# Output-projection RMS norm tail: last square moved to the Scalar engine, one-matmul sum, and per-bank waits into the gate projection

A Trainium2 kernel in raw Bass, reviewed for correctness before it was run.

## The reference

~~~python
import jax, jax.numpy as jnp
from jax import lax
import numpy as np
D_MODEL = 2048
BATCH = 1
SEQ = 256
DEPTH = 1
DEC_BATCH = 8
DEC_SEQ = 8
PAST_LEN = 2048
PAGE_SIZE = 128
E_A = D_MODEL // 2
HA = 4
DA = E_A // HA
CHUNK = 128
HB = 4
E_B = D_MODEL // 2
DV = E_B // HB
DK = DV // 2
K_B = HB * DK
GATE_RANK = 16
GATE_TAU = 16.0
GLA_CHUNK = 16
PLE_DIM = 256
EPS = 1e-6
SPLIT_SIZES = (E_A, E_A, E_A, K_B, K_B, E_B, E_B, GATE_RANK, D_MODEL, D_MODEL)
N_IN = sum(SPLIT_SIZES)
kernel_name = "hybrid_gmlp_gla_gated_merge_step"
def rms_norm(x, g):
    xf = x.astype(jnp.float32)
    y = xf * lax.rsqrt(jnp.mean(xf * xf, axis=-1, keepdims=True) + EPS)
    return (y * g.astype(jnp.float32)).astype(x.dtype)
def split_cols(t):
    outs, off = [], 0
    for s in SPLIT_SIZES:
        outs.append(t[..., off:off + s])
        off += s
    return outs
def chunk_spatial_gate(u, v, w_s, b_s):
    B, L, _ = v.shape
    n_c = -(-L // CHUNK)
    pad = n_c * CHUNK - L
    vp = jnp.pad(v, ((0, 0), (0, pad), (0, 0))).reshape(B, n_c, CHUNK, HA, DA)
    mask = jnp.tril(jnp.ones((CHUNK, CHUNK), dtype=bool))
    w = jnp.where(mask[None], w_s, jnp.zeros((), w_s.dtype))
    s = jnp.einsum('gts,bcsgd->bctgd', w, vp) + b_s.T[None, None, :, :, None]
    s = s.reshape(B, n_c * CHUNK, E_A)[:, :L]
    return u * s
def gla(q, k, v, log_a, s0):
    B, L = q.shape[:2]
    n_c = -(-L // GLA_CHUNK)
    pad = n_c * GLA_CHUNK - L
    def blocks(t):
        t = jnp.pad(t, ((0, 0), (0, pad), (0, 0), (0, 0)))
        return t.reshape(B, n_c, GLA_CHUNK, HB, t.shape[-1]).transpose(1, 0, 3, 2, 4)
    qc, kc, vc, ac = blocks(q), blocks(k), blocks(v), blocks(log_a)
    mask = jnp.tril(jnp.ones((GLA_CHUNK, GLA_CHUNK), dtype=bool))
    def step(S, inp):
        qb, kb, vb, ab = inp
        qb = qb.astype(jnp.float32)
        kb = kb.astype(jnp.float32)
        vb = vb.astype(jnp.float32)
        b = jnp.cumsum(ab.astype(jnp.float32), axis=-2)
        q_t = qb * jnp.exp(b)
        k_t = kb * jnp.exp(-b)
        att = jnp.where(mask, jnp.einsum('bhtd,bhsd->bhts', q_t, k_t), 0.0)
        o = jnp.einsum('bhts,bhsv->bhtv', att, vb) + jnp.einsum('bhtd,bhdv->bhtv', q_t, S)
        b_last = b[..., -1:, :]
        k_d = kb * jnp.exp(b_last - b)
        S = jnp.exp(b_last[..., 0, :])[..., None] * S + jnp.einsum('bhsd,bhsv->bhdv', k_d, vb)
        return S, o
    S, o = lax.scan(step, s0.astype(jnp.float32), (qc, kc, vc, ac))
    o = o.transpose(1, 0, 3, 2, 4).reshape(B, n_c * GLA_CHUNK, HB, DV)[:, :L]
    return o.astype(v.dtype), S.astype(s0.dtype)
def layer(x, p, s0, g_pre, w_in, g_v, w_s, b_s, w_a2, b_a, g_o, w_pa, w_pb, w_o, g_post, w_pg, w_pe):
    B, L, _ = x.shape
    xn = rms_norm(x, g_pre)
    u_a, v_a, z_a, q_b, k_b, v_b, z_b, a_lr, m_a, m_b = split_cols(xn @ w_in)
    v_a = rms_norm(v_a, g_v)
    y_a = chunk_spatial_gate(u_a, v_a, w_s, b_s) * jax.nn.silu(z_a)
    log_a = jax.nn.log_sigmoid((a_lr @ w_a2 + b_a).astype(jnp.float32)) / GATE_TAU
    q = q_b.reshape(B, L, HB, DK) * (DK ** -0.5)
    k = k_b.reshape(B, L, HB, DK)
    v = v_b.reshape(B, L, HB, DV)
    o, s_new = gla(q, k, v, log_a.reshape(B, L, HB, DK), s0)
    y_b = rms_norm(o, g_o).reshape(B, L, E_B) * jax.nn.silu(z_b)
    m = jax.nn.sigmoid(m_a) * (y_a @ w_pa) + jax.nn.sigmoid(m_b) * (y_b @ w_pb)
    h = x + rms_norm(m @ w_o, g_post)
    h = h + jax.nn.sigmoid(h @ w_pg) * (p @ w_pe)
    return h, s_new, v_a
def setup_inputs(seed: int = 0) -> dict:
    key = jax.random.key(seed)
    ks = jax.random.split(key, 20)
    f32 = jnp.float32
    nrm = lambda k, shape, scale: jax.random.normal(k, shape, f32) * scale
    return {
        "x_prompt": nrm(ks[0], (BATCH, SEQ, D_MODEL), 1.0),
        "x_sample": nrm(ks[1], (DEC_BATCH, DEC_SEQ, D_MODEL), 1.0),
        "p_prompt": nrm(ks[2], (DEPTH, BATCH, SEQ, PLE_DIM), 1.0),
        "p_sample": nrm(ks[3], (DEPTH, DEC_BATCH, DEC_SEQ, PLE_DIM), 1.0),
        "state_gla": nrm(ks[4], (DEPTH, DEC_BATCH, HB, DK, DV), 0.5),
        "g_pre": 1.0 + nrm(ks[5], (DEPTH, D_MODEL), 0.05),
        "w_in": nrm(ks[6], (DEPTH, D_MODEL, N_IN), D_MODEL ** -0.5),
        "g_v": 1.0 + nrm(ks[7], (DEPTH, E_A), 0.05),
        "w_s": nrm(ks[8], (DEPTH, HA, CHUNK, CHUNK), CHUNK ** -0.5),
        "b_s": 1.0 + nrm(ks[9], (DEPTH, HA, CHUNK), 0.1),
        "w_a2": nrm(ks[10], (DEPTH, GATE_RANK, K_B), GATE_RANK ** -0.5),
        "b_a": nrm(ks[11], (DEPTH, K_B), 0.1),
        "g_o": 1.0 + nrm(ks[12], (DEPTH, HB, DV), 0.05),
        "w_pa": nrm(ks[13], (DEPTH, E_A, D_MODEL), E_A ** -0.5),
        "w_pb": nrm(ks[14], (DEPTH, E_B, D_MODEL), E_B ** -0.5),
        "w_o": nrm(ks[15], (DEPTH, D_MODEL, D_MODEL), D_MODEL ** -0.5),
        "g_post": 1.0 + nrm(ks[16], (DEPTH, D_MODEL), 0.05),
        "w_pg": nrm(ks[17], (DEPTH, D_MODEL, D_MODEL), D_MODEL ** -0.5),
        "w_pe": nrm(ks[18], (DEPTH, PLE_DIM, D_MODEL), PLE_DIM ** -0.5),
    }
def reference(x_prompt, x_sample, p_prompt, p_sample, state_gla, g_pre, w_in, g_v, w_s, b_s,
              w_a2, b_a, g_o, w_pa, w_pb, w_o, g_post, w_pg, w_pe):
    hp, hs = x_prompt, x_sample
    sp_list, ss_list, cv_list = [], [], []
    for i in range(DEPTH):
        wts = (g_pre[i], w_in[i], g_v[i], w_s[i], b_s[i], w_a2[i], b_a[i], g_o[i],
               w_pa[i], w_pb[i], w_o[i], g_post[i], w_pg[i], w_pe[i])
        s0_prompt = jnp.zeros((hp.shape[0], HB, DK, DV), hp.dtype)
        hp, s_p, _ = layer(hp, p_prompt[i], s0_prompt, *wts)
        hs, s_s, v_s = layer(hs, p_sample[i], state_gla[i], *wts)
        sp_list.append(s_p)
        ss_list.append(s_s)
        cv_list.append(v_s)
    state_gla_prompt = jnp.stack(sp_list)
    state_gla_sample = jnp.stack(ss_list)
    chunk_v_sample = jnp.stack(cv_list)
    return (hp, hs, state_gla_prompt, state_gla_sample, chunk_v_sample)
_drawn_inputs = setup_inputs
def setup_inputs(seed=0):
    import zlib
    import numpy as np
    out = dict(_drawn_inputs(seed))
    spreads = {}
    factors = {}
    for name, (base, spread) in spreads.items():
        noise = np.random.default_rng([zlib.crc32(name.encode()), seed]).standard_normal(out[name].shape)
        drawn = base * np.exp(spread * noise) if base else spread * noise
        out[name] = __import__('jax').numpy.asarray(drawn.astype(out[name].dtype))
    for name, factor in factors.items():
        out[name] = (out[name] * factor).astype(out[name].dtype)
    return out
~~~

## The kernel before

This version passed the check below.

Parts that the change does not touch are left out, as marked.

~~~python
from contextlib import ExitStack, contextmanager
import concourse.bass as bass
import numpy as np
from concourse import mybir
F32, F32R, I32 = mybir.dt.float32, mybir.dt.float32r, mybir.dt.int32
ACT = mybir.ActivationFunctionType
ALU = mybir.AluOpType
P = 128
D = 2048
SEQ, CHUNK = 256, 128
DEC_B, DEC_L = 8, 8
DEC = DEC_B * DEC_L
T = SEQ + DEC
EA = EB = D // 2
HA, HB = 4, 4
WAVE = 4
DV, DK = EB // HB, EB // HB // 2
RANK, TAU, EPS = 16, 16.0, 1e-6
PLE = 256
KX = D // P
KE = EA // P
UK = 8
BLK = 32
NBLK = SEQ // BLK
MID = BLK // 2 - 1
GRP = BLK // DEC_L
S_K = 0
S_Q = S_K + HB
S_V = S_Q + HB
S_ZB = S_V + KE
S_VA = S_ZB + KE
S_ZA = S_VA + KE
S_U = S_ZA + KE
S_GATE = S_U + KE
S_WO = S_GATE + 3 * KX
S_PE = S_WO + KX
S_PG = S_PE + 2
STEPS = S_PG + KX
UNITS = 2 * STEPS
C_GPRE, C_GV, C_GO, C_BA, C_GPOST, C_PARAMS = 0, KX, KX + KE, KX + 2 * KE, KX + 2 * KE + HB, 2 * KX + 2 * KE + HB
C_ID, C_ONE, C_ATT, C_ATS, C_RESET = 0, P, 2 * P, 3 * P, 3 * P + DEC
C_CONSTS = C_RESET + T
class Tally:
    def __init__(self, sem, value=0):
        self.sem, self.base, self.k = sem, value, 0
    @property
    def value(self):
        return self.base + self.k
    def up(self, ins):
        ins.then_inc(self.sem, 1)
        self.k += 1
    def next(self, eng, n=1):
        self.k += n
        eng.wait_ge(self.sem, self.value)
@contextmanager
def repeat(eng, n, per):
    starts = {t: t.value for t in per}
    with eng.Fori(0, n) as i:
# ... lines 59 to 65 left out
def build(nc, A, O):
    ctx = ExitStack()
    with ctx:
        XC = 8
        XB = KX // XC
        def sem(name):
            return ctx.enter_context(nc.semaphore(name))
        KB = 1024
        start = -(-nc.sbuf_base // 64) * 64
        SMALL = 19 * KB + 256
        total = 188 * KB + SMALL
        ctx.enter_context(nc.sbuf_tensor("arena", [P, (total + start - nc.sbuf_base + 3) // 4 + 1], F32))
# ... lines 78 to 81 left out
        TB = T * 4
# ... lines 83 to 167 left out
        bank = [ctx.enter_context(nc.psum_tensor(f"bank{b}", [P, 512], F32)) for b in range(8)]
        VT_STEPS = {S_V + 5: (0, 4), S_V + 7: (4, 2), S_ZB: (6, 2), S_ZB + 2: (8, 4), S_ZB + 3: (12, 7), S_ZB + 4: (19, 7),
                    S_ZB + 5: (26, 6)}
        OP_BANKS = ((6, 7), (2, 3))
        PE_BANKS = ((4, 5, 6, 7), (0, 1, 2, 3), (4, 5, 6, 7), (0, 1, 2, 3))
        VAT_STEPS = (0, 0, 0, 0, 4, 4, 4, 4, 0, 3, 5, 5, 3)
        O_NORM = S_ZA + 5
        D64, D128, DDEC = NBLK, NBLK + 4, NBLK + 5
        PG_BANKS = (4, 5, 6, 7)
        Q_BANKS = (6, 7, 0, 1)
        NORM_BANK = 3
        x_loaded = [sem(f"x_loaded{c}") for c in range(XC)]
        x_first, w_first = sem("x_first_loaded"), sem("w_first_loaded")
        x_third, w_third = sem("x_third_loaded"), sem("w_third_loaded")
        hi_half, lo_half = sem("w_half_hi"), sem("w_half_lo")
        par_loaded, consts_loaded, alrw_loaded = sem("par_loaded"), sem("consts_loaded"), sem("alrw_loaded")
        raw_loaded = [sem(f"raw_loaded{q}") for q in range(4)]
        hi_ready = sem("hi_ready")
        lo_ready = sem("lo_ready")
        units_used = sem("units_used")
        acc_read = sem("acc_read")
        alrw_ready = sem("alrw_ready")
        x_rounded, x_split = sem("x_rounded"), sem("x_split")
        alr_done, alr_ready = sem("alr_done"), sem("alr_ready")
        alr_stored, alr_loaded, alr_summed = sem("alr_stored"), sem("alr_loaded"), sem("alr_summed")
        tables_loaded = sem("tables_loaded")
        squared = sem("squared")
        sq_ready = sem("sq_ready")
        o_squared = sem("o_squared")
        sum_done = sem("sum_done")
        var_ready = sem("var_ready")
        r_ready = sem("r_ready")
        r_stored, r_spread = sem("r_heads_stored"), sem("r_o_loaded")
        logits_done = sem("logits_done")
        absneg_ready, softplus_ready = sem("absneg_ready"), sem("softplus_ready")
        spans_ready, exps_ready = sem("spans_ready"), sem("exps_ready")
        gla_in = sem("gla_in")
        att_zeroed, att_done, att_masked = sem("att_zeroed"), sem("att_done"), sem("att_masked")
        att_copied = sem("att_copied")
        kdt_ready = sem("kdt_ready")
        vt_ready = sem("vt_ready")
        kts_ready, vts_ready = sem("kts_ready"), sem("vts_ready")
        parts_hi, parts_lo = sem("parts_rounded"), sem("parts_split")
        rows_stored, rows_loaded = sem("rows_stored"), sem("rows_loaded")
        ps_done, ps_copied = sem("prompt_state_done"), sem("prompt_state_copied")
        op_done, op_copied = sem("o_prompt_done"), sem("o_prompt_copied")
        q_zeroed, q_ready = sem("q_zeroed"), sem("q_among_zeros_ready")
        oq_done, oq_copied = sem("o_old_states_done"), sem("o_old_states_copied")
        kv_done, st_ready = sem("kv_done"), sem("st_ready")
# ... lines 217 to 236 left out
        a_rows = nc.dram_tensor("a_rows", (P // BLK, BLK, T), F32, kind="Internal").ap()
        r_rows = nc.dram_tensor("r_rows", (HB, T), F32, kind="Internal").ap()
        v_rows = nc.dram_tensor("v_rows", (DEC_B, 2, 2, DEC_L, EB), F32, kind="Internal").ap()
        k_rows = nc.dram_tensor("k_rows", (DEC_B, 2, 2, DEC_L, HB * DK), F32, kind="Internal").ap()
        block = ctx.enter_context(nc.Block())
        @block.sync
        def _(sp):
# ... lines 244 to 251 left out
            for k in (2, 3):
                half = slice(WAVE * (k % 2), WAVE * (k % 2) + WAVE)
                sp.dma_start(x_sb[:, k:k + 1, :], A["x_t"][:, k:k + 1, :]).then_inc(x_third if k == 2 else x_loaded[1], 16)
                sp.dma_start(raw[:, 1, half], A["w_units"][1][:, half]).then_inc(w_third if k == 2 else raw_loaded[1], 16)
            for c in range(2, 4):
                load_x(c)
# ... lines 258 to 288 left out
                    store_part(0, n)
                if n in (2, 3):
                    sp.wait_ge(parts_lo, 2)
                    store_part(1, n - 2)
                if 4 <= n < 4 + HB:
                    sp.wait_ge(rows_stored, 16 * 8)
                    load_rows(n - 4)
            with sp.Fori(turn + 3, UNITS // 4) as i:
                for q in range(4):
                    sp.wait_ge(lo_ready, 4 * i + (q - 3))
                    sp.dma_start(raw[:, q], A["w_units"][4 * i + q]).then_inc(raw_loaded[q], 16)
        @block.scalar
        def _(act):
            sig_t, m_full_t, out_t = Tally(sig_done), Tally(m_full), Tally(out_ready)
            def copy_o_prompt(n):
                act.wait_ge(op_done, n + 1)
                for c in range(2):
                    i = 4 * n + 2 * c
                    act.activation(o_sb[:, i:i + 2, 0:SEQ],
                                   bank[OP_BANKS[n][c]][:, :].rearrange("p (i t) -> p i t", i=2), ACT.Copy)\
                       .then_inc(op_copied, 1)
            def split_hi(s, i=None):
                for half in range(2):
                    q = 2 * (s % 2) + half
                    turn = 16 * ((s + 2) // 2 + 1)
                    used = 2 * (s + 2) + half - 3
                    act.wait_ge(raw_loaded[q], turn if i is None else 16 * i + turn)
                    act.wait_ge(units_used, used if i is None else 4 * i + used)
                    act.activation(whi[:, q], raw[:, q], ACT.Copy).then_inc(hi_ready, 1)
            act.dma_start(raw[:, 0, 0:WAVE], A["w_units"][0][:, 0:WAVE]).then_inc(w_first, 16)
            act.dma_start(raw[:, 0, WAVE:UK], A["w_units"][0][:, WAVE:UK]).then_inc(raw_loaded[0], 16)
            act.wait_ge(att_zeroed, 1)
            act.activation(small["warm"][0:1, 1:2], att1[0:1, 0, 0:1], ACT.Copy).then_inc(tables_loaded, 1)
            act.wait_ge(par_loaded, 16)
            for c in range(XC):
                for k in (2 * c, 2 * c + 1):
                    if k == 0:
                        act.wait_ge(x_first, 16)
                    elif k == 2:
                        act.wait_ge(x_third, 16)
                    else:
                        act.wait_ge(x_loaded[c], 16)
                    act.activation(xhi[:, k, :], x_sb[:, k, :], ACT.Copy, scale=col(C_GPRE, k)).then_inc(x_rounded, 1)
                    if k in (0, 2):
# ... lines 333 to 337 left out
                if c > 1:
                    act.wait_ge(raw_loaded[c % 4], 16 * (c // 4 + 1))
                    if c >= 4:
                        act.wait_ge(units_used, c - 3)
                    act.activation(whi[:, c % 4], raw[:, c % 4], ACT.Copy).then_inc(hi_ready, 1)
                act.activation(squares[:, 2 * c:2 * c + 2, :], x_sb[:, 2 * c:2 * c + 2, :], ACT.Square).then_inc(squared, 1)
# ... lines 344 to 371 left out
            def sigmoid(s):
                act.wait_ge(acc_read, s + 1)
                sig_t.up(act.activation(sig[:, s % 2, :], tmp[:, s % 2, :], ACT.Sigmoid))
            def copy_banks(dst, banks, rows, done):
# ... lines 376 to 437 left out
            for b, s in enumerate(range(S_ZA, S_U)):
# ... lines 439 to 443 left out
                if b == 0:
                    act.wait_ge(var_ready, 2)
                    act.activation(tmp[:, 2, 0:DEC + 2], tmp[:, 2, 0:DEC + 2], ACT.Sqrt).then_inc(rv_root, 1)
                    root(2, tmp[0:DEC, 2, DEC + 2:DEC + 3], tmp[0:DEC, 2, DEC + 2:DEC + 3])
                    act.wait_ge(ws_masked, 2)
                    act.wait_ge(rv_root, 1)
                    act.wait_ge(r_ready, 2)
                    for n, dst in enumerate((ws_0, wst)):
                        act.activation(dst[:], wst[:], ACT.Copy, scale=tmp[:, 2, DEC + n:DEC + n + 1]).then_inc(ws_scaled, 1)
                    act.activation(wsb[0:DEC], wsb[0:DEC], ACT.Copy, scale=tmp[0:DEC, 2, DEC + 2:DEC + 3])\
                       .then_inc(ws_scaled, 1)
# ... lines 455 to 481 left out
            for j, s in enumerate(range(S_U, S_GATE)):
                split_hi(s)
                act.wait_ge(y_full, j + 1)
                act.activation(yhi[0][:, j, :], tmp[:, 2 + j % 2, :], ACT.Copy).then_inc(y_rounded, 1)
                act.wait_ge(yb_full, j + 1)
                act.activation(yhi[1][:, j, :], o_sb[:, j, :], ACT.Copy, scale=col(C_GO, j)).then_inc(y_rounded, 1)
            with repeat(act, KX // 2, {sig_t: 4, m_full_t: 2}) as i:
                for b in range(2):
                    for g in range(3):
                        n = 3 * b + g
                        for half in range(2):
                            q = 2 * (n % 2) + half
                            turn = 16 * ((S_GATE + n + 2) // 2 + 1)
                            used = 2 * (S_GATE + n + 2) + half - 3
                            act.wait_ge(raw_loaded[q], 48 * i + turn)
                            act.wait_ge(units_used, 12 * i + used)
                            act.activation(whi[:, q], raw[:, q], ACT.Copy).then_inc(hi_ready, 1)
                        if g < 2:
                            act.wait_ge(acc_read, 6 * i + (S_GATE + n + 1))
                            sig_t.up(act.activation(sig[:, g, :], tmp[:, g, :], ACT.Sigmoid))
                        else:
                            m_full_t.next(act)
                            act.activation(mhi[:, 2 * i + b, :], tmp[:, 2, :], ACT.Copy).then_inc(m_rounded, 1)
            act.wait_ge(units_used, 2 * S_WO)
            act.dma_start(p_raw[:], A["p_t"]).then_inc(p_loaded, 16)
            for c in range(4):
                act.dma_start(h_sb[:, 4 * c:4 * c + 4, :], A["x_t"][:, 4 * c:4 * c + 4, :]).then_inc(xr_loaded[c], 16)
            for b in range(2):
                split_hi(S_WO + b)
            act.wait_ge(p_loaded, 16)
            act.activation(p_hi[:], p_raw[:], ACT.Copy).then_inc(p_rounded, 1)
            with repeat(act, KX // 2 - 1, {}) as i:
                for b in range(2):
                    split_hi(S_WO + 2 + b, i)
            act.activation(small["warm"][0:1, 0:1], par[0:1, 0:1], ACT.Sqrt, scale=0.0)\
               .then_inc(tables_loaded, 1)
            root(4, r_tok[:, :], r_tok[:, :])
            def round_h(k):
                act.wait_ge(h_full, k + 1)
                act.activation(mhi[:, k, :], h_sb[:, k, :], ACT.Copy).then_inc(h_rounded, 1)
            for n in range(4):
                act.wait_ge(units_used, 2 * S_PE + n + 1)
                for c in range(4 if n < 3 else 3):
                    act.activation(pe_out[:, 4 * n + c, :], bank[PE_BANKS[n][c]][:, 0:T], ACT.Copy).then_inc(pe_read, 1)
                if n == 3:
                    act.activation(last_hi[:], whi[:, 3, UK - PLE // P:UK].bitcast(F32), ACT.Copy).then_inc(last_kept, 1)
                    act.wait_ge(last_kept, 1)
                act.wait_ge(raw_loaded[n], 16 * (S_PG // 2 + 1))
                act.activation(whi[:, n], raw[:, n], ACT.Copy).then_inc(hi_ready, 1)
                round_h(2 * n)
                round_h(2 * n + 1)
            for c in range(4, KX // 2):
                q, u = c % 4, 2 * S_PG + c
                act.wait_ge(raw_loaded[q], 16 * (u // 4 + 1))
                act.wait_ge(units_used, u - 3)
                act.activation(whi[:, q], raw[:, q], ACT.Copy).then_inc(hi_ready, 1)
                round_h(2 * c)
                round_h(2 * c + 1)
            def last_gate(s, b, i=None, used=None, at_=None):
                used = used or 2 * s + 2
                if s >= S_PG + 2:
                    n = S_PE + s - S_PG - 1
                    act.wait_ge(acc_read, n if i is None else 2 * i + n)
                act.wait_ge(units_used, used if i is None else 4 * i + used)
                sig_t.up(act.activation(sig[:, b, :], bank[at_ or b][:, 0:T], ACT.Sigmoid))
            def store(j):
# ... lines 548 to 567 left out
        def _(dve):
# ... lines 569 to 574 left out
            def then(ins):
                own.up(ins)
                dve.wait_ge(dve_own, own.value)
            def low(q, ready, used):
                dve.wait_ge(hi_ready, ready)
                dve.wait_ge(units_used, used)
                dve.tensor_tensor(wlo[:, q], raw[:, q], whi[:, q].bitcast(F32), ALU.subtract).then_inc(lo_ready, 1)
            def split_lo(s, i=None):
# ... lines 583 to 585 left out
            def sums(s, i=None, by=4):
                dve.wait_ge(units_used, 2 * s + 2 if i is None else by * i + (2 * s + 2))
            def variance(out, src, n):
                then(dve.tensor_scalar(out, src, 1.0 / n, EPS, ALU.mult, ALU.add))
# ... lines 590 to 594 left out
            for c in range(XC):
# ... lines 596 to 607 left out
                if c > 1:
                    dve.wait_ge(hi_ready, c + 1)
                    if c >= 4:
                        dve.wait_ge(units_used, c - 3)
                    dve.tensor_tensor(wlo[:, c % 4], raw[:, c % 4], whi[:, c % 4].bitcast(F32), ALU.subtract)\
                       .then_inc(lo_ready, 1)
# ... lines 614 to 620 left out
            add_squares(XC - 1)
            dve.tensor_tensor(squares[:, 0, :], squares[:, 0, :], squares[:, 1, :], ALU.add).then_inc(sq_ready, 1)
            dve.wait_ge(consts_loaded, 16 * 5)
            r = r_tok[:, :]
# ... lines 625 to 634 left out
            for s in range(S_K + 2, S_V):
                if s == S_Q + 1:
                    dve.wait_ge(alr_loaded, 16 * (P // BLK))
                    then(dve.tensor_tensor(alr_2[:], alr_4[:, 0:2, :], alr_4[:, 2:4, :], ALU.add))
                    dve.tensor_tensor(alr_1[:, :], alr_2[:, 0, :], alr_2[:, 1, :], ALU.add).then_inc(alr_summed, 1)
                split_lo(s)
                if s == S_K + 2:
# ... lines 642 to 656 left out
                if s == S_Q + 2:
                    dve.wait_ge(logits_done, 1)
                    for h in range(HB):
                        own.up(dve.tensor_scalar(k_dec[:, h, :], bank[2 + h][:, 0:T], col(C_BA, h), None, ALU.add))
                    dve.wait_ge(dve_own, own.value)
                    dve.scalar_tensor_tensor(cum[:], k_dec[:], -1.0, k_dec[:], ALU.mult, ALU.min)\
                       .then_inc(absneg_ready, 1)
                if s == S_Q + 3:
                    dve.wait_ge(softplus_ready, 1)
                    then(dve.scalar_tensor_tensor(k_dec[:], k_dec[:], 0.0, cum[:], ALU.min, ALU.subtract))
                    for h in range(HB):
                        own.up(dve.tensor_tensor_scan(cum[:, h, :], con[:, C_RESET:C_RESET + T], k_dec[:, h, :], 0.0,
                                                      ALU.mult, ALU.add))
                    dve.wait_ge(dve_own, own.value)
            ends = q_dec[:, :, 0:SEQ].rearrange("p h (c t) -> p h c t", t=BLK)[:, :, :, BLK - 1]
            ends_d = q_dec[:, :, SEQ:T].rearrange("p h (c t) -> p h c t", t=DEC_L)[:, :, :, DEC_L - 1]
# ... lines 673 to 735 left out
            def some_v_to_tokens(s):
                if s in VT_STEPS:
                    first, n = VT_STEPS[s]
                    dve.wait_ge(acc_read, S_V + 4 if first + n <= 16 else S_V + KE)
                    for m in range(first, first + n):
                        v_to_tokens(m)
            for t, s in enumerate(range(S_V, S_ZB)):
# ... lines 743 to 749 left out
                if t >= 6:
                    dve.wait_ge(dve_own, own.value)
                    for n in range(4 * (t - 6), 4 * (t - 6) + 4):
                        k_dec_to_tokens(n)
# ... lines 754 to 765 left out
            for t, s in enumerate(range(S_ZB, S_VA)):
# ... lines 767 to 783 left out
                if t == 1:
                    dve.wait_ge(acc_read, S_V + KE)
                    for n in range(2 * (P // BLK)):
                        v_dec_to_tokens(n)
# ... lines 788 to 811 left out
            def some_to_tokens(step):
                if VAT_STEPS[step]:
                    dve.wait_ge(acc_read, S_VA + (4 if step < KE else KE))
                for n in range(sum(VAT_STEPS[:step]), sum(VAT_STEPS[:step + 1])):
                    va_to_tokens(n)
# ... lines 817 to 823 left out
            for b, s in enumerate(range(S_ZA, S_U)):
# ... lines 825 to 829 left out
                if b == 0:
                    dve.wait_ge(sum_done, 2)
                    parts = ((slice(0, P), slice(0, DEC + 2)), (slice(0, DEC), slice(DEC + 2, DEC + 3)))
                    for rows, cols in parts:
                        own.up(dve.tensor_scalar(tmp[rows, 2, cols], bank[2][rows, cols], 1.0 / EA, EPS, ALU.mult, ALU.add))
                    dve.wait_ge(dve_own, own.value)
                    (rows, cols), last = parts
                    then(dve.reciprocal(tmp[rows, 2, cols], tmp[rows, 2, cols]))
                    rows, cols = last
                    dve.reciprocal(tmp[rows, 2, cols], tmp[rows, 2, cols]).then_inc(var_ready, 1)
                gate_input(s, KE + b)
                if s == O_NORM:
# ... lines 842 to 869 left out
            for j, s in enumerate(range(S_U, S_GATE)):
# ... lines 871 to 876 left out
                if j >= 2:
                    dve.wait_ge(y_split, 2 * j - 2)
                dve.wait_ge(acc_read, acc_t.value)
                dve.tensor_tensor(tmp[:, 2 + j % 2, :], tmp[:, j % 2, :], za_gate[:, j, :], ALU.mult).then_inc(y_full, 1)
                if j:
                    y_low(j - 1)
# ... lines 883 to 885 left out
            with repeat(dve, KX // 2, {acc_t: 6, sig_t: 4, own: 2, m_full_t: 2, m_round_t: 2}) as i:
                for b in range(2):
                    for g in range(3):
                        n = 3 * b + g
                        for half in range(2):
                            u = 2 * (S_GATE + n + 2) + half
                            low(2 * (n % 2) + half, 12 * i + (u + 1), 12 * i + (u - 3))
                        sums(S_GATE + n, i, 12)
                        if g < 2:
                            acc_t.up(dve.tensor_tensor(tmp[:, g, :], bank[n % 2][:, 0:T], r, ALU.mult))
                    sig_t.next(dve, 2)
                    own.up(dve.tensor_tensor(tmp[:, 2, :], bank[2][:, 0:T], sig[:, 0, :], ALU.mult))
                    acc_t.up(dve.tensor_tensor(tmp[:, 3, :], bank[3][:, 0:T], sig[:, 1, :], ALU.mult))
                    dve.wait_ge(acc_read, acc_t.value)
                    m_full_t.up(dve.tensor_tensor(tmp[:, 2, :], tmp[:, 2, :], tmp[:, 3, :], ALU.add))
                    m_round_t.next(dve)
                    dve.tensor_tensor(mlo[:, 2 * i + b, :], tmp[:, 2, :], mhi[:, 2 * i + b, :].bitcast(F32),
                                      ALU.subtract).then_inc(m_split, 1)
                    dve.wait_ge(m_split, 2 * i + (b + 1))
            def wo_sums(s, i=None, j=None):
                u = 2 * (s + 2)
                q = 2 * (s % 2)
                low(q, *((u + 1, u - 3) if i is None else (4 * i + (u + 1), 4 * i + (u - 3))))
                sums(s, i)
                acc_t.up(dve.tensor_copy(mo_sb[:, j, :], bank[s % 2][:, 0:T]))
                if s != S_WO + KX - 1:
                    low(q + 1, *((u + 2, u - 2) if i is None else (4 * i + (u + 2), 4 * i + (u - 2))))
            for b in range(2):
                wo_sums(S_WO + b, None, b)
            dve.wait_ge(p_rounded, 1)
            dve.tensor_tensor(p_lo[:], p_raw[:], p_hi[:].bitcast(F32), ALU.subtract).then_inc(p_split, 1)
            with repeat(dve, KX // 2 - 2, {acc_t: 2}) as i:
                for b in range(2):
                    wo_sums(S_WO + 2 + b, i, 2 * i + (2 + b))
            for b in range(2):
                wo_sums(S_WO + KX - 2 + b, None, KX - 2 + b)
            dve.wait_ge(acc_read, acc_t.value)
            dve.tensor_tensor(tmp[:, 0, :], mo_sb[:, KX - 1, :], mo_sb[:, KX - 1, :], ALU.mult).then_inc(sum_last, 1)
            low(3, 2 * S_PE + 4, 2 * S_PE)
            dve.wait_ge(sum_done, 4)
            variance(r_tok[:, :], bank[NORM_BANK][:, 0:T], D)
            def h_norm(k):
                dve.scalar_tensor_tensor(mo_sb[:, k, :], mo_sb[:, k, :], col(C_GPOST, k), r, ALU.mult, ALU.mult)\
                   .then_inc(hn_ready, 1)
            def h_add(k):
                if k % 4 == 0:
                    dve.wait_ge(xr_loaded[k // 4], 16)
                dve.wait_ge(hn_ready, k + 1)
                dve.tensor_tensor(h_sb[:, k, :], h_sb[:, k, :], mo_sb[:, k, :], ALU.add).then_inc(h_full, 1)
            def h_low(k):
                dve.wait_ge(h_rounded, k + 1)
                dve.tensor_tensor(mlo[:, k, :], h_sb[:, k, :], mhi[:, k, :].bitcast(F32), ALU.subtract)\
                   .then_inc(h_split, 1)
            dve.wait_ge(r_ready, 4)
            dve.wait_ge(sum_last, 1)
            h_norm(0)
            h_norm(1)
            h_add(0)
            for c in range(KX // 2):
                for k in (2 * c, 2 * c + 1):
                    if k + 2 < KX:
                        h_norm(k + 2)
                    if k + 1 < KX:
                        h_add(k + 1)
                    h_low(k)
                u = 2 * S_PG + c
                if c == 3:
                    dve.wait_ge(lo_ready, 2 * S_PE + 4)
                    dve.tensor_copy(last_lo[:], wlo[:, 3, UK - PLE // P:UK].bitcast(F32)).then_inc(last_kept, 1)
                    dve.wait_ge(last_kept, 2)
                low(c % 4, u + 1, u - 3 if c >= 4 else 2 * S_PE + c + 1)
            def output(j, b, pe_j=None):
                sig_t.next(dve)
                acc_t.up(dve.tensor_tensor(tmp[:, b, :], sig[:, b, :], pe_out[:, j, :] if pe_j is None else pe_j, ALU.mult))
                dve.wait_ge(acc_read, acc_t.value)
                out_t.up(dve.tensor_tensor(pe_out[:, j, :], tmp[:, b, :], h_sb[:, j, :], ALU.add))
                dve.wait_ge(out_ready, out_t.value)
            for j in range(2):
                split_lo(S_PG + 2 + j)
# ... lines 965 to 974 left out
        def _(pool):
            own = Tally(pool_own)
            def then(ins):
                own.up(ins)
                pool.wait_ge(pool_own, own.value)
            for x in (att1, att0, att_s):
                pool.memset(x[:], 0.0).then_inc(att_zeroed, 1)
# ... lines 982 to 985 left out
            def add_squares(x, first, last):
                if first:
                    then(pool.tensor_tensor(v_sum[:, :], x, x, ALU.mult))
                else:
                    then(pool.tensor_tensor(v_sq[:, :], x, x, ALU.mult))
                    add = pool.tensor_tensor(v_sum[:, :], v_sum[:, :], v_sq[:, :], ALU.add)
                    if last:
                        add.then_inc(sq_ready, 1)
                    else:
                        then(add)
            def gate(n, out):
                pool.wait_ge(sig_done, n + 1)
                pool.tensor_tensor(out, tmp[:, n % 2, :], sig[:, n % 2, :], ALU.mult).then_inc(gate_ready, 1)
            for t in range(KE):
                gate(t, zb_gate[:, t, :])
# ... lines 1001 to 1003 left out
            for c in range(KE):
                pool.wait_ge(acc_read, S_VA + c + 1)
                if c == 1:
                    pool.wait_ge(op_done, 2)
# ... lines 1008 to 1012 left out
            for b in range(KE):
# ... lines 1014 to 1017 left out
                if 1 <= b <= 2:
                    for h in (2 * b - 2, 2 * b - 1):
                        o_h = o_sb[:, 2 * h:2 * h + 2, :]
                        then(pool.tensor_tensor(o_sq[:, h], o_h, o_h, ALU.mult))
                        add = pool.tensor_tensor(o_sum[:, h, :], o_sq[:, h, 0, :], o_sq[:, h, 1, :], ALU.add)
                        add.then_inc(o_squared, 1)
                if b >= 4:
                    pool.wait_ge(sp_read, 4 * (b - 3))
# ... lines 1026 to 1029 left out
            for j in range(KE):
                pool.wait_ge(r_spread, 16)
                then(pool.tensor_tensor(o_sb[:, j, :], o_sb[:, j, :], r_o[:, j // 2, :], ALU.mult))
                pool.tensor_tensor(o_sb[:, j, :], o_sb[:, j, :], zb_gate[:, j, :], ALU.mult).then_inc(yb_full, 1)
            pool.wait_ge(acc_read, S_WO + 1)
            then(pool.tensor_tensor(sig[:, 0, :], mo_sb[:, 0, :], mo_sb[:, 0, :], ALU.mult))
            with repeat(pool, KX - 3, {own: 2}) as i:
                pool.wait_ge(acc_read, i + (S_WO + 2))
                then(pool.tensor_tensor(sig[:, 1, :], mo_sb[:, i + 1, :], mo_sb[:, i + 1, :], ALU.mult))
                then(pool.tensor_tensor(sig[:, 0, :], sig[:, 0, :], sig[:, 1, :], ALU.add))
            pool.wait_ge(acc_read, S_WO + KX - 1)
            then(pool.tensor_tensor(sig[:, 1, :], mo_sb[:, KX - 2, :], mo_sb[:, KX - 2, :], ALU.mult))
            pool.tensor_tensor(sig[:, 0, :], sig[:, 0, :], sig[:, 1, :], ALU.add).then_inc(sq_ready, 1)
        @block.tensor
        def _(pe):
            def product(acc, q, hi, lo, k0, first, last, used=True, wait_k=None):
                for k in range(UK):
                    if wait_k is not None:
# ... lines 1048 to 1051 left out
                    m = pe.matmul(acc, l, hi[:, k0 + k, :], start=False, stop=last and k == UK - 1)
                m.then_inc(units_used, 1)
            def ready(u, i=None, by=4):
                pe.wait_ge(lo_ready, u + 1 if i is None else by * i + (u + 1))
            def step(s, hi, lo, i=None, by=2, free=None, wait_k=None, acc=None):
                if free is not False:
                    n = s - 1 if free is None else free
                    pe.wait_ge(acc_read, n if i is None else by * i + n)
                acc = acc or bank[s % 2]
                for half in range(2):
# ... lines 1062 to 1081 left out
            for c in range(XC):
                for k in (2 * c, 2 * c + 1):
# ... lines 1084 to 1098 left out
                    for n, w in enumerate(blocks):
                        m = pe.matmul(bank[n][:, 0:T], wlo[:, c % 4, w, :], xhi[:, k, :], start=False, stop=k == KX - 1)
                m.then_inc(units_used, 1)
            pe.wait_ge(alrw_ready, 1)
            rank_parts().then_inc(alr_done, 1)
            pe.wait_ge(consts_loaded, 16 * 5)
            pe.wait_ge(sq_ready, 1)
            pe.matmul(bank[5][:, 0:T], ones, squares[:, 0, :], start=True, stop=True).then_inc(sum_done, 1)
            for s in range(S_Q, S_V):
                n = s - S_Q
# ... lines 1109 to 1112 left out
                if n == 1:
                    pe.wait_ge(alr_summed, 1)
                    pe.wait_ge(acc_read, S_Q)
                    for h in range(HB):
                        rows = slice(BLK * h, BLK * h + BLK)
# ... lines 1118 to 1204 left out
            for b, s in enumerate(range(S_ZA, S_U)):
                step(s, xhi, xlo)
                if b == 0:
                    pe.wait_ge(sq_ready, 2)
                    pe.wait_ge(oq_copied, 2)
                    sum_partitions(bank[2][:, 0:DEC], v_sum[:, SEQ:T])
# ... lines 1211 to 1245 left out
            with repeat(pe, KX // 2, {}) as i:
                for b in range(2):
                    for g in range(2):
                        step(S_GATE + 3 * b + g, xhi, xlo, i, 6)
                    s = S_GATE + 3 * b + 2
                    pe.wait_ge(y_split, 2 * KE)
                    pe.wait_ge(acc_read, 6 * i + (s - 1))
                    for half in range(2):
                        ready(2 * s + half, i, 12)
                        product(bank[2 + half][:, 0:T], 2 * (s % 2) + half, yhi[half], ylo[half], 0, True, True)
            step(S_WO, mhi, mlo, wait_k=m_split)
            step(S_WO + 1, mhi, mlo)
            with repeat(pe, KX // 2 - 1, {}) as i:
                for b in range(2):
                    step(S_WO + 2 + b, mhi, mlo, i)
            pe.wait_ge(p_split, 1)
            for n in range(4):
                if n == 1:
                    pe.wait_ge(acc_read, S_PE)
                if n >= 2:
                    pe.wait_ge(pe_read, 4 * (n - 1))
                ready(2 * S_PE + n)
                for c in range(4 if n < 3 else 3):
                    if n == 0 and c == 2:
                        pe.wait_ge(sq_ready, 3)
                        pe.matmul(bank[NORM_BANK][:, 0:T], ones, sig[:, 0, :], start=True, stop=False)
                        pe.wait_ge(sum_last, 1)
                        pe.matmul(bank[NORM_BANK][:, 0:T], ones, tmp[:, 0, :], start=False, stop=True)\
                          .then_inc(sum_done, 1)
                    if n == 1 and PE_BANKS[n][c] == NORM_BANK:
                        pe.wait_ge(var_ready, 4)
                    for k in range(PLE // P):
                        m = three(bank[PE_BANKS[n][c]][:, 0:T], whi[:, n, 2 * c + k, :], wlo[:, n, 2 * c + k, :],
                                  p_hi[:, k, :], p_lo[:, k, :], k == 0, k == PLE // P - 1)
                m.then_inc(units_used, 1)
            pe.wait_ge(pe_read, 12)
            for c in range(KX // 2):
                for k in (2 * c, 2 * c + 1):
                    w = range(WAVE * (k % 2), WAVE * (k % 2) + WAVE)
                    pe.wait_ge(h_rounded, k + 1)
                    pe.wait_ge(hi_ready, 2 * S_PG + c + 1)
                    for n in range(WAVE):
                        pe.matmul(bank[PG_BANKS[n]][:, 0:T], whi[:, c % 4, w[n], :], mhi[:, k, :], start=k == 0, stop=False)
                    pe.wait_ge(h_split, k + 1)
                    for n in range(WAVE):
                        pe.matmul(bank[PG_BANKS[n]][:, 0:T], whi[:, c % 4, w[n], :], mlo[:, k, :], start=False, stop=False)
                    pe.wait_ge(lo_ready, 2 * S_PG + c + 1)
                    for n in range(WAVE):
                        m = pe.matmul(bank[PG_BANKS[n]][:, 0:T], wlo[:, c % 4, w[n], :], mhi[:, k, :], start=False,
                                      stop=k == KX - 1)
                m.then_inc(units_used, 1)
            pe.wait_ge(pe_read, 15)
            for b in range(2):
                step(S_PG + WAVE + b, mhi, mlo, free=False)
            with repeat(pe, KX // 2 - 3, {}) as i:
                for b in range(2):
                    step(S_PG + WAVE + 2 + b, mhi, mlo, i, free=S_PE + WAVE + 1 + b)
            pe.wait_ge(last_kept, 2)
            for k in range(PLE // P):
                m = three(bank[2][:, 0:T], last_hi[:, k, :], last_lo[:, k, :], p_hi[:, k, :], p_lo[:, k, :], k == 0,
                          k == PLE // P - 1)
            m.then_inc(last_done, 1)
def columns():
    sizes = (EA, EA, EA, HB * DK, HB * DK, EB, EB, RANK, D, D)
# ... lines 1310 to 1312 left out
def constants():
# ... lines 1314 to 1319 left out
    c[:, C_ATS:C_ATS + DEC] = np.tile((s // DEC_L == t // DEC_L) & (t >= s), (P // DEC, 1))
# ... lines 1321 to 1324 left out
def kernel(**inputs):
# ... lines 1326 to 1335 left out
    at = [0]
    def add(w, c):
        for k in range(0, w.shape[0], UK * P):
            units[at[0]] = w[k:k + UK * P, c:c + P].reshape(UK, P, P).transpose(1, 0, 2)
# ... lines 1340 to 1386 left out
    A = {n: nc.dram_tensor(f"in_{n}", v.shape, F32, kind="ExternalInput").ap() for n, v in arrays.items()}
    O = {n: nc.dram_tensor(f"out_{n}", s, F32, kind="ExternalOutput").ap() for n, s in outs.items()}
# ... lines 1389 to 1399 left out
~~~

## The change

The change shortens the serial path between the last `w_o` step and the post-norm. The Scalar engine squares the last `w_o` block straight from its PSUM bank while the Vector engine copies the same block to `mo_sb`. The Vector engine then adds that square to the running sum from GpSimd, so one ones-matmul replaces an accumulating pair. The low split of the last `w_pe` unit moves behind the variance, and the first `w_pg` matmuls wait for each PSUM bank separately instead of for all four.

~~~diff
--- before.py
+++ after.py
@@ -191,9 +191,9 @@
         alr_done, alr_ready = sem("alr_done"), sem("alr_ready")
         alr_stored, alr_loaded, alr_summed = sem("alr_stored"), sem("alr_loaded"), sem("alr_summed")
         tables_loaded = sem("tables_loaded")
         squared = sem("squared")
-        sq_ready = sem("sq_ready")
+        sq_ready, last_squared = sem("sq_ready"), sem("last_squared")
         o_squared = sem("o_squared")
         sum_done = sem("sum_done")
         var_ready = sem("var_ready")
         r_ready = sem("r_ready")
@@ -306,10 +306,10 @@
                     i = 4 * n + 2 * c
                     act.activation(o_sb[:, i:i + 2, 0:SEQ],
                                    bank[OP_BANKS[n][c]][:, :].rearrange("p (i t) -> p i t", i=2), ACT.Copy)\
                        .then_inc(op_copied, 1)
-            def split_hi(s, i=None):
-                for half in range(2):
+            def split_hi(s, i=None, halves=(0, 1)):
+                for half in halves:
                     q = 2 * (s % 2) + half
                     turn = 16 * ((s + 2) // 2 + 1)
                     used = 2 * (s + 2) + half - 3
                     act.wait_ge(raw_loaded[q], turn if i is None else 16 * i + turn)
@@ -509,11 +509,16 @@
             for b in range(2):
                 split_hi(S_WO + b)
             act.wait_ge(p_loaded, 16)
             act.activation(p_hi[:], p_raw[:], ACT.Copy).then_inc(p_rounded, 1)
-            with repeat(act, KX // 2 - 1, {}) as i:
+            with repeat(act, KX // 2 - 2, {}) as i:
                 for b in range(2):
                     split_hi(S_WO + 2 + b, i)
+            split_hi(S_WO + KX - 2)
+            split_hi(S_WO + KX - 1, halves=(0,))
+            act.wait_ge(units_used, 2 * (S_WO + KX - 1) + 2)
+            act.activation(tmp[:, 0, :], bank[(S_WO + KX - 1) % 2][:, 0:T], ACT.Square).then_inc(last_squared, 1)
+            split_hi(S_WO + KX - 1, halves=(1,))
             act.activation(small["warm"][0:1, 0:1], par[0:1, 0:1], ACT.Sqrt, scale=0.0)\
                .then_inc(tables_loaded, 1)
             root(4, r_tok[:, :], r_tok[:, :])
             def round_h(k):
@@ -907,9 +912,13 @@
                 q = 2 * (s % 2)
                 low(q, *((u + 1, u - 3) if i is None else (4 * i + (u + 1), 4 * i + (u - 3))))
                 sums(s, i)
                 acc_t.up(dve.tensor_copy(mo_sb[:, j, :], bank[s % 2][:, 0:T]))
-                if s != S_WO + KX - 1:
+                if s == S_WO + KX - 1:
+                    dve.wait_ge(last_squared, 1)
+                    dve.wait_ge(sq_ready, 3)
+                    dve.tensor_tensor(tmp[:, 1, :], tmp[:, 0, :], sig[:, 0, :], ALU.add).then_inc(sum_last, 1)
+                else:
                     low(q + 1, *((u + 2, u - 2) if i is None else (4 * i + (u + 2), 4 * i + (u - 2))))
             for b in range(2):
                 wo_sums(S_WO + b, None, b)
             dve.wait_ge(p_rounded, 1)
@@ -918,13 +927,11 @@
                 for b in range(2):
                     wo_sums(S_WO + 2 + b, i, 2 * i + (2 + b))
             for b in range(2):
                 wo_sums(S_WO + KX - 2 + b, None, KX - 2 + b)
-            dve.wait_ge(acc_read, acc_t.value)
-            dve.tensor_tensor(tmp[:, 0, :], mo_sb[:, KX - 1, :], mo_sb[:, KX - 1, :], ALU.mult).then_inc(sum_last, 1)
-            low(3, 2 * S_PE + 4, 2 * S_PE)
             dve.wait_ge(sum_done, 4)
             variance(r_tok[:, :], bank[NORM_BANK][:, 0:T], D)
+            low(3, 2 * S_PE + 4, 2 * S_PE)
             def h_norm(k):
                 dve.scalar_tensor_tensor(mo_sb[:, k, :], mo_sb[:, k, :], col(C_GPOST, k), r, ALU.mult, ALU.mult)\
                    .then_inc(hn_ready, 1)
             def h_add(k):
@@ -935,10 +942,10 @@
             def h_low(k):
                 dve.wait_ge(h_rounded, k + 1)
                 dve.tensor_tensor(mlo[:, k, :], h_sb[:, k, :], mhi[:, k, :].bitcast(F32), ALU.subtract)\
                    .then_inc(h_split, 1)
+            dve.wait_ge(acc_read, acc_t.value)
             dve.wait_ge(r_ready, 4)
-            dve.wait_ge(sum_last, 1)
             h_norm(0)
             h_norm(1)
             h_add(0)
             for c in range(KX // 2):
@@ -1266,26 +1273,25 @@
                     pe.wait_ge(pe_read, 4 * (n - 1))
                 ready(2 * S_PE + n)
                 for c in range(4 if n < 3 else 3):
                     if n == 0 and c == 2:
-                        pe.wait_ge(sq_ready, 3)
-                        pe.matmul(bank[NORM_BANK][:, 0:T], ones, sig[:, 0, :], start=True, stop=False)
                         pe.wait_ge(sum_last, 1)
-                        pe.matmul(bank[NORM_BANK][:, 0:T], ones, tmp[:, 0, :], start=False, stop=True)\
+                        pe.matmul(bank[NORM_BANK][:, 0:T], ones, tmp[:, 1, :], start=True, stop=True)\
                           .then_inc(sum_done, 1)
                     if n == 1 and PE_BANKS[n][c] == NORM_BANK:
                         pe.wait_ge(var_ready, 4)
                     for k in range(PLE // P):
                         m = three(bank[PE_BANKS[n][c]][:, 0:T], whi[:, n, 2 * c + k, :], wlo[:, n, 2 * c + k, :],
                                   p_hi[:, k, :], p_lo[:, k, :], k == 0, k == PLE // P - 1)
                 m.then_inc(units_used, 1)
-            pe.wait_ge(pe_read, 12)
             for c in range(KX // 2):
                 for k in (2 * c, 2 * c + 1):
                     w = range(WAVE * (k % 2), WAVE * (k % 2) + WAVE)
                     pe.wait_ge(h_rounded, k + 1)
                     pe.wait_ge(hi_ready, 2 * S_PG + c + 1)
                     for n in range(WAVE):
+                        if k == 0:
+                            pe.wait_ge(pe_read, 9 + n)
                         pe.matmul(bank[PG_BANKS[n]][:, 0:T], whi[:, c % 4, w[n], :], mhi[:, k, :], start=k == 0, stop=False)
                     pe.wait_ge(h_split, k + 1)
                     for n in range(WAVE):
                         pe.matmul(bank[PG_BANKS[n]][:, 0:T], whi[:, c % 4, w[n], :], mlo[:, k, :], start=False, stop=False)
~~~

## The check

The check is the build for the chip, then a run in the instruction-level simulator with its race detector on. The run must end, and the outputs must be finite and agree with the reference within bounds. The ways it can end:

A. it passes
B. a data race: two accesses to the same memory (SBUF, PSUM or DRAM) that nothing orders, a PSUM bank conflict among them
C. a semaphore race: a wait that different increments can meet, or an increment or clear that is not ordered with a wait and can change what the wait sees
D. deadlock or hang: instructions wait on each other for ever, whether the build finds the cycle, the simulator stops, or the run times out
E. NaN or inf turns up in an output or on the way
F. wrong values: finite, but they differ from the reference by more than the check allows
G. a read of memory that was never written or still holds another tile's data, or an access out of bounds
H. the build refuses the kernel: no space, an operand or instruction that the hardware rules do not allow, or a check of the builder such as low-precision accumulation
I. the chip stops the program with an error

## The review, before the run

Constants: S_WO=96, S_PE=112, S_PG=114. The last `w_o` step is s=111, with units 222 and 223 and accumulator `bank[1]`.

**Least trusted: two readers of `bank[1]`.**
- The Scalar engine does `act.wait_ge(units_used, 2 * (S_WO + KX - 1) + 2)`, which is 224, then runs `Square` on `bank[1][:, 0:T]`.
- The Vector engine in `wo_sums(111)` runs `sums(s, i)`, also 224, then `tensor_copy(mo_sb[:, j, :], bank[s % 2][:, 0:T])`.
- The same PE increment releases both. `dve.wait_ge(last_squared, 1)` comes after the copy, and the Scalar engine never waits for `acc_read` 112, so neither read is ordered before the other.
- Nothing earlier staggers them reliably. The `whi` copy and `wlo` subtract for unit 226 need only `units_used` 223, so they can run while PE works on unit 223. Both engines can then be parked on 224.
- Both reads cover 128 partitions and 320 columns, several hundred cycles each, so they overlap.
- They are reads of the same data, so values alone would agree. The Trainium skill's PSUM page, however, counts ScalarE-read against VectorE-read on one bank and quadrant as a collision, with wrong data and an error.
- Elsewhere in the code shown, each bank in use has a single reading engine: the Vector engine for the sums, the Scalar engine for `pe_out`. The old code also squared from `mo_sb`, not PSUM.

**Reuse of `bank[1]`.** PE writes it next at n=1, c=1. PE has by then waited `sum_last`, which follows `last_squared`, and `acc_read` 112. Safe.

**`tmp` and `sig`.**
- `tmp[:, 0]` was last read by the Scalar engine's own gate sigmoid. That read is closed through `sig_done` and `m_full` before `Square` writes it.
- `tmp[:, 1]` is free for the Vector engine after `sig_t.next(dve, 2)`.
- The add reads `tmp[:, 0]` after `last_squared` and `sig[:, 0]` after `sq_ready` 3, GpSimd's final increment.
- PE reads `tmp[:, 1]` after `sum_last`. `sum_done` 4 protects the later `output` writes, and the new `sig[:, 0]` writes come after PE work that follows `sum_last`.

**Counts.**
- The Scalar loop now has 6 trips, covering s=98 to 109, so units up to 223 are split before the straight-line code.
- `split_hi(110)` makes units 224 and 225 with `units_used` 221 and 222. The halves of 111 make 226 and 227 with 223 and 224. `raw_loaded` is 16·57 for each.
- The order of `hi_ready` is unchanged. `lo_ready` reaches 227 before the add and 228 from `low(3, 228, 224)`.

**Deadlock.**
- PE needs `lo_ready` 224 for unit 223. `wo_sums(109)` supplies it.
- GpSimd needs `acc_read` 111 for `sq_ready` 3. The copy at s=110 supplies it.
- PE at n=0 needs `lo_ready` 225 and then `sum_last`. The Vector engine then gets `sum_done` 4, posts the variance and does unit 227. The Scalar engine has posted `hi_ready` 228 before it waits for the variance in `root(4, ...)`. No cycle.

**`pe_read`.** Increments 9 to 12 come from copies of banks 4 to 7 at n=2. `PG_BANKS[n]` is 4+n, so `9 + n` matches each bank. All four waits are passed before the later matmul groups.

**`mo_sb`.** `dve.wait_ge(acc_read, acc_t.value)` now sits before `h_norm`, so the copy of block 15 has landed. GpSimd's reads of the other blocks ended before `sq_ready` 3. The dropped `sum_last` wait guarded a read of `mo_sb` that no longer exists.

**Numerics and layout.** The sum holds the same 16 squares. One matmul with `start=True, stop=True` into bank 3 is well formed. Every access is `[128, T]` and written before it is read.

The one suspicion left open is the unordered pair of readers on `bank[1]`. It is harmless only if the detector ignores read against read.

A 0.33, B 0.58, C 0.02, D 0.03, E 0.01, F 0.01, G 0.01, H 0.01, I 0.00

Forecast: B

## The result

The version failed with a data race.

~~~text
PsumBankConflict: PSUM bank conflict (core 0): Activation READ(bank1) and the earlier DVE READ(bank1) both use PSUM bank 1, partitions 0-31, and nothing orders them: the earlier instruction is DVE instruction #652 and engine Activation is only synchronized with DVE instructions through #647. Two engines may not access one 2048-byte PSUM bank within the same 32-partition quadrant at the same time, reads included and whether or not their bytes overlap (here partitions 0-127 on DVE and 0-127 on Activation): the bank is one single-ported RAM per partition and the hardware does not arbitrate. On trn2 the NEFF runs to completion and NRT reports TRAINIUM_NC_ERROR_TYPE_PSUM_COLLISION (NRT_EXEC_COMPLETED_WITH_ERR, code 1004), a colliding read can return corrupted data and a colliding Activation or DVE write is mostly dropped; measured for every pairing of a PE write, an Activation read or write and a DVE read or write in one block, clean across quadrants and across banks. Order the two with a semaphore wait, or put them on different banks. (neuron-cc's scheduler fences such pairs, in a pass concourse does not run; Tile serializes the accesses to each PSUM bank.)
Prior Instruction I-2245 : DVE TensorCopy wait:S[units_used]>=224 out=[dt.float32@mo_123_set+4800:[[5120, 128], [1, 320]]] in=[dt.float32@bank1_set:[[512, 128], [1, 320]]]  update:S[acc_read]++1
Current Instruction I-1007 : ACT Activation wait:S[units_used]>=224 out=[dt.float32@tmp_131_set:[[1280, 128], [1, 320]]] in=[dt.float32@bank1_set:[[512, 128], [1, 320]], 0, 1, 0] func=ActivationFunctionType.Square  update:S[last_squared]++1
~~~

## The repair

A later version passed the same check. Against the failing version:

~~~diff
--- before.py
+++ after.py
@@ -906,24 +906,24 @@
                     m_round_t.next(dve)
                     dve.tensor_tensor(mlo[:, 2 * i + b, :], tmp[:, 2, :], mhi[:, 2 * i + b, :].bitcast(F32),
                                       ALU.subtract).then_inc(m_split, 1)
                     dve.wait_ge(m_split, 2 * i + (b + 1))
             def wo_sums(s, i=None, j=None):
                 u = 2 * (s + 2)
                 q = 2 * (s % 2)
                 low(q, *((u + 1, u - 3) if i is None else (4 * i + (u + 1), 4 * i + (u - 3))))
                 sums(s, i)
-                acc_t.up(dve.tensor_copy(mo_sb[:, j, :], bank[s % 2][:, 0:T]))
                 if s == S_WO + KX - 1:
                     dve.wait_ge(last_squared, 1)
                     dve.wait_ge(sq_ready, 3)
                     dve.tensor_tensor(tmp[:, 1, :], tmp[:, 0, :], sig[:, 0, :], ALU.add).then_inc(sum_last, 1)
-                else:
+                acc_t.up(dve.tensor_copy(mo_sb[:, j, :], bank[s % 2][:, 0:T]))
+                if s != S_WO + KX - 1:
                     low(q + 1, *((u + 2, u - 2) if i is None else (4 * i + (u + 2), 4 * i + (u - 2))))
             for b in range(2):
                 wo_sums(S_WO + b, None, b)
             dve.wait_ge(p_rounded, 1)
             dve.tensor_tensor(p_lo[:], p_raw[:], p_hi[:].bitcast(F32), ALU.subtract).then_inc(p_split, 1)
             with repeat(dve, KX // 2 - 2, {acc_t: 2}) as i:
                 for b in range(2):
                     wo_sums(S_WO + 2 + b, i, 2 * i + (2 + b))
             for b in range(2):
~~~

## Which parts matter

Each of these was run through the same check:

- only the part of the repair at lines 915 to 915 (from `acc_t.up(dve.tensor_copy(mo_sb[:, j, :], bank[s % 2][:, 0:T]))`) of the failing version: was refused by the build ("AssertionError: (SemaphoreHandle(name='acc_read', num=124), 0, 2) /   line 1394, in kernel: build(nc, A, O) /   line 572, in build: @block.vector")
- only the part of the repair at lines 920 to 920 (from `else:`) of the failing version: was refused by the build ("AssertionError: (SemaphoreHandle(name='acc_read', num=124), 4, 2) /   line 1396, in kernel: build(nc, A, O) /   line 572, in build: @block.vector")

## Why

**The fault.** The change gives `bank[1]`, which holds the accumulator of the last `w_o` step, a second reader. S_WO is 96 and KX is 16, so that step is s = 111.

The Scalar engine runs `act.wait_ge(units_used, 2 * (S_WO + KX - 1) + 2)`, which is 224. It then runs `act.activation(tmp[:, 0, :], bank[(S_WO + KX - 1) % 2][:, 0:T], ACT.Square)`.

The Vector engine runs `sums(s, i)`, also 224, and then `acc_t.up(dve.tensor_copy(mo_sb[:, j, :], bank[s % 2][:, 0:T]))`. The message prints `wait:S[units_used]>=224` for both instructions.

One PE increment therefore releases both reads. The first wait that puts the Vector engine behind the square is `dve.wait_ge(last_squared, 1)`, and in the failing version it stands after the copy. It orders the add behind the square and does nothing for the copy. Before the square, the Scalar engine waits for nothing that the copy or a later Vector instruction posts.

**The numbers in the message.** The Scalar engine is synchronized with the Vector engine only through #647, and the copy is #652. The latest Vector work that the Scalar engine learns of before the square comes through PE. Unit 223 is the second half of step 111, and by `ready` its product needs `lo_ready` 224. The subtract that ends `wo_sums(109)` posts that value.

Five Vector instructions follow it: the subtract, copy and subtract of `wo_sums(110)`, then the subtract and copy of `wo_sums(111)`. That places the copy at 647 + 5 = 652 if separate waits are not counted. This reading is inferred: part of the body of `step` is left out, and the tool's numbering rule is not printed.

**The repair.** It moves the copy below the `if s == S_WO + KX - 1:` block. At s = 111 the Vector engine now waits for `last_squared`, waits for `sq_ready`, adds, and only then copies. The square posts `last_squared` on completion, so the copy begins after the Scalar engine's read has ended. That is a real ordering, and it cures the fault.

For every other s the sequence stays `sums`, copy, `low`. The `else:` has to become `if s != S_WO + KX - 1:` because the copy now stands between the two branches.

**Why neither part stands alone.** The edits at lines 915 and 920 are the two halves of one move. Removing the copy alone leaves no `acc_read` increment in the `repeat` loop that declares `{acc_t: 2}`, and the build refused it with `0, 2`. Adding the second copy alone gives four increments per trip, refused with `4, 2`. Neither refusal is about the bank.

**The late `acc_read` 112 does no harm.** GpSimd needs only 111 to post `sq_ready` 3. PE first needs 112 at n = 1, and `dve.wait_ge(acc_read, acc_t.value)` still precedes `h_norm`. The repaired version passed.

The repair leaves the rest of the change as it was: the single ones-matmul, the later `low(3, ...)`, the six-trip Scalar loop and the per-bank `pe_read` waits. None of these is part of the fault.

**Not settled.** The runs do not show whether the two reads would overlap in time on a chip. The cost of the later copy is not measured either.

## On a chip

Yes, probably. By the Trainium skill's PSUM page, a ScalarE read and a VectorE read of one bank and quadrant at the same time raise `PSUM_COLLISION` (status 1004) and mostly return wrong data, measured on trn2. Here one increment releases both reads over the same 320 columns, so overlap is likely, but this kernel was not run on a chip.

## The review in hindsight

The review found the fault and chose the right letter. The deciding step was the comparison of the two waits on 224, followed by "`dve.wait_ge(last_squared, 1)` comes after the copy, and the Scalar engine never waits for `acc_read` 112, so neither read is ordered before the other." It then checked that no earlier wait separates the engines: both the `whi` copy and the `wlo` subtract of unit 226 need no `units_used` count beyond 223.

Its other counts fit the repaired version, which kept those parts of the change and passed.

One real flaw is its closing remark on the pair, "It is harmless only if the detector ignores read against read." The review had already cited read against read as a hardware collision with wrong data. A silent detector would therefore have made the pair pass the check, not made it harmless.

## What to carry to other kernels

When a change makes a second engine read a PSUM bank within the same 32-partition quadrant, treat the two reads as a conflict that must be ordered, for instance with a semaphore wait, even though neither writes. Two waits on the same producer's increment order each reader after the producer and leave the readers unordered with each other. Check that the wait between the readers stands before the second read, not merely before the instruction that uses the first reader's result. When an instruction that increments a counted semaphore moves inside a loop, move it whole, because half of the move changes the increments per trip; the build refused both halves here, but a loop without such a count check may not.
